# A change to a kernel

A Trainium2 kernel in raw Bass. Each change is traced through the code before it is run; then its result is given, and at the end why.

## The inputs

From the reference program:

~~~python
D_MODEL = 1024
BATCH = 1
SEQ = 1024
DEPTH = 2
N_MIXERS = 2
RMS_EPS = 1e-6
ROPE_THETA = 10000.0
Q_BLOCK = 128
MAX_POS_OFFSET = 4096
DA_HEADS = 8
DA_QK_DIM = 64
DA_V_DIM = 2 * DA_QK_DIM
DA_WIDTH = DA_HEADS * DA_V_DIM
MLA_HEADS = 8
MLA_Q_LORA = 384
MLA_KV_LORA = 256
MLA_NOPE = 128
MLA_ROPE = 64
MLA_V = 128
MLA_WIDTH = MLA_HEADS * MLA_V
MLA_IN = MLA_Q_LORA + MLA_KV_LORA + MLA_ROPE + MLA_WIDTH
DEPTH_2 = 1
HEAD_DIM = 64
A_GROUPS = 4
A_WIDTH = A_GROUPS * HEAD_DIM
CHUNK = 128
B_HEADS = 6
B_WIDTH = B_HEADS * HEAD_DIM
DIL_PAIRS = ((128, 1), (512, 4), (2048, 16))
C_HEADS_PER_GROUP = 2
C_GROUPS = len(DIL_PAIRS)
C_HEADS = C_GROUPS * C_HEADS_PER_GROUP
C_WIDTH = C_HEADS * HEAD_DIM
C_DILATIONS = tuple(d for (w, d) in DIL_PAIRS for _ in range(C_HEADS_PER_GROUP))
N_OFFSETS = DIL_PAIRS[0][0] // DIL_PAIRS[0][1] + 1
MIX_WIDTH = A_WIDTH + B_WIDTH + C_WIDTH
IN_WIDTH = 2 * A_WIDTH + 3 * B_WIDTH + 3 * C_WIDTH
D_FF = 2816
CONV_WIDTH = 3
EPS = 1e-6
def setup_inputs(seed=0):
    out = dict(first_inputs(seed))
    for name, value in second_inputs(seed + 1).items():
        if name != "x":
            out[name + "_2"] = value
    return out
def setup_inputs(seed=0):
    import zlib
    import numpy as np
    out = dict(_drawn_inputs(seed))
    spreads = {}
    factors = {'norm_g0': 5.215,
     'lam_q1': 125.824,
     'lam_k1': 64.0,
     'lam_q2': 8.0,
     'lam_k2': 8.0,
     'subln_g': 5.964,
     'ada_b1': 4.129,
     'norm_g1': 8.0,
     'q_a_norm_g': 8.0,
     'kv_a_norm_g': 8.0,
     'g_sgu_2': 5.542,
     'conv_b_2': 4.265,
     'b_sp_2': 2.851}
    for name, (base, spread) in spreads.items():
        noise = np.random.default_rng([zlib.crc32(name.encode()), seed]).standard_normal(out[name].shape)
        drawn = base * np.exp(spread * noise) if base else spread * noise
        out[name] = __import__('jax').numpy.asarray(drawn.astype(out[name].dtype))
    for name, factor in factors.items():
        out[name] = (out[name] * factor).astype(out[name].dtype)
    return out
~~~

## The kernel

This version passes the check below. Parts that the changes do not touch are left out, as marked.

~~~python
import math
from contextlib import ExitStack
import numpy as np
import concourse.bass as bass
from concourse import mybir
F32 = mybir.dt.float32
F32R = mybir.dt.float32r
I32 = mybir.dt.int32
ALU = mybir.AluOpType
ACT = mybir.ActivationFunctionType
AX = mybir.AxisListType
P = 128
# ... lines 13 to 43 left out
    before = (127 - c < r).astype(np.float32)
# ... lines 45 to 55 left out
def _build(nc, A, out, consts, ctx):
# ... lines 57 to 123 left out
    blocks, before, neg_before, causal = (masks[:, i * P:(i + 1) * P] for i in range(4))
# ... lines 125 to 347 left out
    def rope_sign_of_sin(e, turn):
        e.wait_ge(s["rope"], 3 * turn + 3)
        e.tensor_scalar(sin_t, sin_t, rope_sign, None, ALU.mult)
        e.drain()
    def rope_tables_scalar(e, turn):
        e.wait_ge(s["rope"], 3 * turn + 1)
        e.activation(sin_t, sin_t, ACT.Sin).then_inc(s["rope"], 1)
        e.activation(cos_t, cos_t, ACT.Sin).then_inc(s["rope"], 1)
# ... lines 356 to 380 left out
    def scalar_tables(e):
        shift_rows_scalar(e, 0)
        rope_tables_scalar(e, 0)
# ... lines 384 to 940 left out
    def diff_attention(early_parts):
# ... lines 942 to 1478 left out
        def vector(e):
# ... lines 1480 to 1482 left out
            rope_sign_of_sin(e, 0)
# ... lines 1484 to 2001 left out
                elif more:
                    dve_max(e, t.next(), 0)
                if q == 0 and prev is not None:
                    dve_gate(e, prev, 1)
                if q == 0 and more:
                    dve_weights(e, t)
                if q == 4:
                    dve_gate(e, t, 0)
                if q == 2 and wanted(t, BEFORE[1], more):
                    dve_set(e, t, BEFORE[1])
                if q == 2 and more and not t.odd:
                    dve_rope(e, 1, 2 * t.half + 2)
                if q == 5 and more and t.odd:
                    dve_rope(e, 0, 2 * t.half + 3)
                if q not in (1, 2) and wanted(t, BEFORE.get(q), more):
                    dve_set(e, t, BEFORE[q])
                if wanted(t, AFTER.get(q), more):
                    dve_set(e, t, AFTER[q])
                if not more:
                    dve_early(e, early_parts[0], q)
        def vector(e):
            e.sem_inc(gt, 1)
            t0 = Head(0, 0, 0)
            for name in INIT:
                dve_set(e, t0, name, True)
                if name == "Q1":
                    e.drain()
                    dve_rope(e, 0, 1)
            dve_max(e, t0, 0)
            dve_head(e, t0, None)
            with e.Fori(0, 3) as it:
                dve_head(e, Head(2 * it + 1, it, 1), Head(2 * it, it, 0))
                dve_head(e, Head(2 * it + 2, it + 1, 0), Head(2 * it + 1, it, 1))
            dve_head(e, Head(7, 3, 1), Head(6, 3, 0), False)
            dve_gate(e, Head(7, 3, 1), 1)
            for k in range(5, 7):
                early_parts[0].g_low(e, k)
        return dict(sync=sync, tensor=tensor, scalar=scalar, vector=vector, pj=(pj, 56), gated=(gt, 17),
                    first_high=lambda e: act_weights(e, Head(0, 0, 0), True),
                    first_low=lambda e: dve_weights(e, Head(0, 0, 0), True))
    A_W = 256
    B_AT, C_AT, QKV = 2 * A_W, 2 * A_W + 3 * 384, 384
    def spatial_gating(slots_free, halves):
        R = Region(*MIXING)
        VG, UG, SQv, Rv, BSP = R(2, S), R(2, S), R(2, S), R(2, S), R(2, S)
        VTOK, WSP, WT = R(NT, A_W), R(4, P), R(4, P)
        full, fb = slot_full, arrivals(2, 2)
        base = new_tiles(4)
        ld = in_ld[6]
        pj, act, ss, rr, vn, wm = (sem("sg_" + n) for n in ("proj", "act", "sumsq", "rstd", "v_normed", "w_masked"))
        trw, trv, tev, mix, fin = (sem("sg_" + n) for n in ("trw", "trv", "tr_out", "mixed", "done"))
        C = [A_W, A_W + P, 0, P]
        def parts_of(i):
            return (next_split, split[0], split[1], split[0])[i]
        def load(e, i):
            wait(e, s["ws_low"], base + i - 1)
            e.dma_start(raw[i % 2], w_cols("w_in_2", C[i], P)).then_inc(full[i % 2], 16)
        def first_sync(e):
            for i in range(4):
                load(e, i)
        def sync(e):
            e.wait_ge(halves.ready[0], halves.ready[1] + 2 * NT)
            e.wait_ge(s["x_kept"], 64)
            e.dma_start(WSP, A["w_sp_2"].rearrange("g t s -> t g s")).then_inc(ld, 16)
            for g in range(4):
                for n in range(NT):
                    e.dma_start(BSP[64 * (g % 2):64 * (g % 2) + 64, g // 2, n * P:(n + 1) * P],
                                A["b_sp_2"][g:g + 1, :].to_broadcast([64, P])).then_inc(ld, 16)
        def tensor(e):
            e.wait_ge(s["ws_low"], base + 2)
            pe_two_tiles(e, halves, 0, pj)
            for i in range(2, 4):
                e.wait_ge(s["ws_low"], base + i + 1)
                for h in range(2):
                    for k in range(NT):
                        last = mm3(e, banks(2 * i + h), parts_of(i), k, H2, slice(h * HALF, (h + 1) * HALF),
                                   k == 0, k == NT - 1)
                last.then_inc(pj, 1)
            for i in range(2):
                e.wait_ge(act, i + 1)
# ... lines 2082 to 2092 stand in the diff
                    if i == 1 and n == 4:
                        e.wait_ge(tev, 1)
                    bk = (5, 6, 7, 4)[2 * i + n // 4]
                    last = e.transpose(banks(bk)[:, (n % 4) * P:(n % 4 + 1) * P], VG[:, i, n * P:(n + 1) * P], ident)
                    if n % 4 == 3:
                        last.then_inc(trv, 1)
            for i in range(2):
                e.wait_ge(tev, 5)
                for n in range(NT):
                    for g in range(2):
                        last = e.matmul(banks(2 * i + n // 4)[64 * g:64 * g + 64, (n % 4) * P:(n % 4 + 1) * P],
                                        VTOK[:, n, i * P + 64 * g:i * P + 64 * g + 64], WT[:, 2 * i + g, :],
                                        start=True, stop=True)
                last.then_inc(mix, 1)
        def high(e, i):
            split_high(e, raw[i % 2], parts_of(i), (full[i % 2], fb[i % 2] + 16 * (i // 2) + 16),
                       (pj, i - 1) if i > 2 else slots_free[i])
        def first_high(e):
            high(e, 0)
        def first_low(e):
            low(e, 0)
        def low(e, i):
            split_low(e, raw[i % 2], parts_of(i), base + i)
        def scalar(e):
            e.wait_ge(s["x_kept"], 64)
            for i in range(4):
                e.wait_ge(pj, i + 1)
                if i == 1:
                    high(e, 3)
                dst = VG[:, i, :] if i < 2 else UG[:, i - 2, :]
                last = e.activation(dst, banks(2 * i, 2), ACT.Gelu_apprx_tanh)
                if i < 2:
# ... lines 2125 to 2131 stand in the diff
                e.activation(Rv[:, i, :], banks(2 * i, 2), ACT.Ln, bias=eps_c, scale=1.0 / 64)
                e.drain()
# ... lines 2134 to 2139 stand in the diff
                             banks((5, 6, 7, 4)[i]).rearrange("p (a b) -> p a b", a=4), ACT.Copy).then_inc(tev, 1)
        def vector(e):
            low(e, 3)
            e.drain()
            rope_angles(e, 1, posi2, ang2, tn2, tr2)
            rope_sign_of_sin(e, 1)
            e.wait_ge(s["mask_ld"], 16)
            e.wait_ge(ld, 16 * 34)
            for g in range(4):
                last = e.tensor_tensor(WSP[:, g, :], WSP[:, g, :], causal, ALU.mult)
            last.then_inc(wm, 1)
            for i in range(2):
                e.wait_ge(rr, i + 1)
                e.scalar_tensor_tensor(VG[:, i, :], VG[:, i, :], col("g_sgu_2", i), Rv[:, i, :], ALU.mult, ALU.mult)\
                 .then_inc(vn, 1)
            for i in range(2):
                e.wait_ge(mix, i + 1)
                e.tensor_tensor(BSP[:, i, :], BSP[:, i, :], banks(2 * i, 2), ALU.add)
                e.drain()
                e.tensor_tensor(G[:, i, :], BSP[:, i, :], UG[:, i, :], ALU.mult).then_inc(fin, 1)
        return dict(sync=sync, tensor=tensor, scalar=scalar, vector=vector, pj=pj, fin=fin,
                    first_sync=first_sync, first_high=first_high, first_low=first_low,
                    highs=[lambda e, i=i: high(e, i) for i in (1, 2)],
                    lows_of=[lambda e, i=i: low(e, i) for i in (1, 2)])
    MX = Region(*MIXING)
    QB, KB = [MX(S), MX(S)], [MX(S), MX(S)]
    VR, VB = MX(S), MX(NT, P)
    RAWC, SWC = G[:, 7, 0:HALF], G[:, 7, HALF:S]
    mixing_rest = [tuple(p) for p in MX.pieces]
    IDR, BANDR, PAIRSR = (rounded(name, masks_at + at * P, n * P)
                          for name, at, n in (("ident_rounded", 8, 1), ("band_rounded", 9, 2), ("pairs_rounded", 11, 1)))
    PJ = 4
    mp_pj, mp_read = sem("mix_proj"), sem("mix_proj_read")
    mp_swapped, mp_roped = sem("mix_swapped"), sem("mix_roped")
    DIL = (1, 4, 16)
    def mix_columns(p, i):
        return (B_AT if p < 3 else C_AT) + i * QKV + (p % 3) * P
    def mix_sync(e):
        for p in range(6):
            for i in range(3):
                e.wait_ge(s["ws_low"], mp_base if p == 0 else mp_base + 3 * p + i - 2)
                if p == 0 and i == 2:
                    e.wait_ge(s["rope"], 6)
                e.dma_start(raw[i], w_cols("w_in_2", mix_columns(p, i), P)).then_inc(mp_full[i], 16)
    def mix_split_high(e, p, i, first=None):
        split_high(e, raw[i], split[i], (mp_full[i], mp_fb[i] + 16 * p + 16),
                   first if p == 0 else (mp_pj, 6 * p + 2 * i - 4))
    def mix_split_low(e, p, i):
        split_low(e, raw[i], split[i], mp_base + 3 * p + i)
    def mix_chunk(e, p, c, parts=(0, 1)):
        if parts[0] == 0:
            if c % 2 == 0:
                e.wait_ge(s["ws_low"], mp_base + 3 * p + c // 2 + 1)
            wait(e, mp_read, 6 * p + c)
        for k in range(parts[0] * NT // 2, (parts[-1] + 1) * NT // 2):
            last = mm3(e, banks(PJ), split[c // 2], k, H2, slice((c % 2) * HALF, (c % 2 + 1) * HALF),
                       k == 0, k == NT - 1)
        if parts[-1] == 1:
            last.then_inc(mp_pj, 1)
    def dilated(x, t, n):
        d = DIL[t]
        return x.rearrange("p (r j) -> p j r", r=d)[:, n * HALF // d:(n + 1) * HALF // d, :]
    def natural(x, t):
        return x.rearrange("p (j r) -> p j r", r=DIL[t])
    def mix_read(e, p, c):
        e.wait_ge(mp_pj, 6 * p + c + 1)
        n = c % 2
        if p < 3:
            if c < 2:
                last = e.activation(QB[p % 2][:, n * HALF:(n + 1) * HALF], banks(PJ), ACT.Copy)
            else:
                dst = KB[p % 2] if c < 4 else VR
                last = e.activation(dst[:, (1 - n) * HALF:(2 - n) * HALF], banks(PJ)[:, ::-1], ACT.Copy)
            last.then_inc(mp_read, 1)
        elif c < 4:
            wait(e, mp_roped, 4 * (p - 3) + c)
            e.activation(RAWC, banks(PJ), ACT.Copy).then_inc(mp_read, 1)
            e.drain()
            for i in range(4):
                last = e.activation(SWC[32 * i:32 * i + 32, :], RAWC[32 * (i ^ 1):32 * (i ^ 1) + 32, :], ACT.Copy)
            last.then_inc(mp_swapped, 1)
        else:
            e.activation(dilated(VR, p - 3, n), natural(banks(PJ), p - 3), ACT.Copy).then_inc(mp_read, 1)
    def mix_rope(e, p, c):
        n, t = c % 2, p - 3
        hs = slice(n * HALF, (n + 1) * HALF)
        dst = dilated((QB if c < 2 else KB)[p % 2], t, n)
        e.wait_ge(mp_swapped, 4 * t + c + 1)
        e.tensor_tensor(dst, natural(RAWC, t), natural(cos_t[:, hs], t), ALU.mult)
        e.tensor_tensor(SWC, SWC, sin_t[:, hs], ALU.mult)
        e.drain()
        e.tensor_tensor(dst, dst, natural(SWC, t), ALU.add).then_inc(mp_roped, 1)
    def stick_breaking(prev):
        R = Region(*mixing_rest)
        NEG = rounded("mask_rounded", R.at(P), P)
        ST = [R(2, HALF + 1) for _ in range(2)]
        BW = [R(2, HALF) for _ in range(3)]
        PT = [R(2, 4, P) for _ in range(2)]
# ... lines 2238 to 3127 left out
~~~

## The check

Each version is built for the chip and then run in the instruction-level simulator with its race detector on. The run must end, and the outputs must be finite and agree with the reference within bounds. A version can fail by a data race, a semaphore race, a deadlock, NaN or inf, wrong values, a read of memory that it has not written, or a refusal by the build. The simulator fills memory that was never written with NaN and refuses most reads of bytes that still belong to an earlier tile.

## Change 1, to the kernel above

~~~diff
--- before.py
+++ after.py
@@ -2082,11 +2082,12 @@
                 for h in range(2):
                     last = e.matmul(banks(2 * i + h), blocks, SQv[:, i, h * HALF:(h + 1) * HALF], start=True, stop=True)
                 last.then_inc(ss, 1)
-            e.wait_ge(act, 4)
+            e.wait_ge(act, 3)
             e.wait_ge(wm, 1)
             for g in range(4):
                 last = e.transpose(banks(4)[:, g * P:(g + 1) * P], WSP[:, g, :], ident)
             last.then_inc(trw, 1)
+            e.wait_ge(act, 4)
             for i in range(2):
                 e.wait_ge(vn, i + 1)
                 for n in range(NT):
@@ -2125,7 +2126,6 @@
                     e.drain()
                     last = e.activation(SQv[:, i, :], dst, ACT.Square)
                 last.then_inc(act, 1)
-            rope_tables_scalar(e, 1)
             exp_and_log(e)
             for i in range(2):
                 e.wait_ge(ss, i + 1)
@@ -2134,6 +2134,7 @@
                 e.activation(Rv[:, i, :], Rv[:, i, :], ACT.Exp, scale=-0.5).then_inc(rr, 1)
             e.wait_ge(trw, 1)
             e.activation(sq_of(WT), banks(4), ACT.Copy).then_inc(tev, 1)
+            rope_tables_scalar(e, 1)
             for i in range(4):
                 e.wait_ge(trv, i + 1)
                 e.activation(VTOK[:, 4 * (i % 2):4 * (i % 2) + 4, (i // 2) * P:(i // 2 + 1) * P],
~~~

### Trace

1. The hunks in order.
   - Hunk 1, `tensor`: the wait before the four `WSP` transposes into bank 4 falls from `act` 4 to `act` 3. A wait on `act` 4 is added after `trw`, before the `VG` transposes.
   - Hunk 2, `scalar`: `rope_tables_scalar(e, 1)` is removed between the Gelu loop and `exp_and_log(e)`. It touches `sin_t`, `cos_t` and the semaphore `s["rope"]`.
   - Hunk 3, `scalar`: the same call is inserted after the copy of bank 4 into `WT`, hence after `e.wait_ge(trw, 1)`, and before the `trv` loop.

2. Hunk 1: is bank 4 free at `act` 3? The projections fill `banks(2 * i + h)`, so i = 2 uses banks 4 and 5, and i = 3 uses banks 6 and 7. ScalarE reads `banks(2 * i, 2)` and ends each trip with `last.then_inc(act, 1)`. For i = 0, 1 `last` is the Square; for i = 2, 3 it is the Gelu. The third increment is therefore attached to the Gelu that reads banks 4 and 5. The Trainium skill's PSUM page says that engine-attached updates fire on instruction completion, so `act` 3 means bank 4 has been read. The i = 3 Gelu may still run, but on banks 6 and 7, which are different banks from 4. No collision.

3. Do the later transposes keep their guard? They write `(5, 6, 7, 4)[2 * i + n // 4]`. Trip i = 0, n = 0..3 writes bank 5, n = 4..7 bank 6; i = 1, n = 0..3 bank 7, n = 4..7 bank 4. Banks 6 and 7 need the i = 3 Gelu to be finished: the new `e.wait_ge(act, 4)` stands before this loop. Bank 4 is reused only behind `e.wait_ge(tev, 1)`, which is the `WT` copy. The squares' sums go to banks 0 to 3, behind `act` 1 and 2. Hunk 1 holds.

4. Hunks 2 and 3: which waits travel with the call? `rope_tables_scalar(e, 1)` waits for `s["rope"]` at 3 * 1 + 1 = 4, then its two Sin activations raise the semaphore to 5 and 6. Turn 0 uses values 1, then 2 and 3, and `rope_sign_of_sin(e, 0)` waits for 3. The body of `rope_angles` is left out; the numbering leaves it one increment per turn (to 1 and to 4), with the two Sin increments supplying the rest.

5. Who needs `s["rope"]` at 6? `rope_sign_of_sin(e, 1)` waits for 3 * 1 + 3 = 6. In this block's `vector`, it is the fourth call: `low(e, 3)`, drain, `rope_angles(e, 1, ...)`, `rope_sign_of_sin(e, 1)`. Only afterwards come the waits on `mask_ld` and `ld`, the four `WSP` multiplications by `causal`, and `last.then_inc(wm, 1)`. `mix_sync` also waits for 6 at p = 0, i = 2.

6. Can ScalarE reach the Sins without `wm`? Its order is now: four Gelus, `exp_and_log`, Ln and Exp for i = 0, 1 (waits `ss` 1 and 2, raises `rr` to 2), then `e.wait_ge(trw, 1)`, the `WT` copy, then the Sins. `trw` is raised only by the fourth `WSP` transpose on TensorE, which stands behind `e.wait_ge(wm, 1)`. `wm` is raised only by VectorE's fourth masking multiplication.

7. Running it with values. TensorE: `act` 3 passes, then it stands at `wm` >= 1 with `wm` = 0. ScalarE: `act` = 4, `ss` = 2, `rr` = 2, then it stands at `trw` >= 1 with `trw` = 0. VectorE: after the angles `rope` = 4, and it stands at `rope` >= 6. The increments to 5 and 6 are behind ScalarE's wait. The cycle is VectorE -> Sins on ScalarE -> `trw` on TensorE -> `wm` on VectorE. Each engine runs its own stream and waits in program order, so nothing later can slip ahead.

8. Could the removed position have been neutral? Before the change the Sins came after `act` 4 and needed only `rope` 4 from VectorE, which precedes VectorE's wait for 6; that route had no cycle. Relaxing `act` 4 to 3 does not affect the new one, because `wm` is still required. `sin_t` and `cos_t` gain no unordered access: the sign multiplication still follows value 6, and so does the third load of `mix_sync`.

9. Weighing. The bank 4 transposes are guarded. The three-engine cycle is independent of timing and comes at the first and only pass through this block; no wrong value or race precedes it. The one unseen part is the body of `rope_angles`, whose count the constants 1, 3, 4 and 6 fix. The forecast is a deadlock with `rope` at 4, `wm` at 0 and `trw` at 0.

Verdict before the run: it deadlocks (chance of passing: 2 in 100).

### Result

The version deadlocked.

~~~text
DeadlockException: Deadlock detected!
simulate(): machine quiescent with 22 timeline(s) still parked — deadlock:
  core 0 I-12177: parked on SemWait { wait: SyncWait { sync_type: semaphore, id: 220, ant_name: Some("sg_w_masked"), wait_mode: sem_ge_imm, wait_value: Some(1), wait_reg: None }, receive_overhead_ns: 29 }
  core 0 I-16272: parked on SemWait { wait: SyncWait { sync_type: semaphore, id: 96, ant_name: Some("barrier_Pool_Activation_PE_DVE_SP_gather"), wait_mode: sem_ge_imm, wait_value: Some(4), wait_reg: None }, receive_overhead_ns: 8 }
  core 0 I-2320: parked on SemWait { wait: SyncWait { sync_type: semaphore, id: 221, ant_name: Some("sg_trw"), wait_mode: sem_ge_imm, wait_value: Some(1), wait_reg: None }, receive_overhead_ns: 8 }
[cut]
~~~

## Trying a fix

Step 7 found this cycle: `sg_w_masked` >= 1 (I-12177) is TensorE's `wm` wait, `sg_trw` >= 1 (I-2320) ScalarE's. The cut message shows no `rope` wait. The Sins must precede `trw`; directly after the `Exp` loop they need only `ss`, already raised without `wm`.

~~~diff
--- before.py
+++ after.py
@@ -2133,7 +2133,7 @@
                 e.drain()
                 e.activation(Rv[:, i, :], Rv[:, i, :], ACT.Exp, scale=-0.5).then_inc(rr, 1)
+            rope_tables_scalar(e, 1)
             e.wait_ge(trw, 1)
             e.activation(sq_of(WT), banks(4), ACT.Copy).then_inc(tev, 1)
-            rope_tables_scalar(e, 1)
             for i in range(4):
                 e.wait_ge(trv, i + 1)
~~~

The Sins now need `rope` 4 and the finished `Exp` loop. TensorE raises `ss` to 2 before it waits for `wm`, so `rope` reaches 6, VectorE masks `WSP`, and `trw` follows. They still follow the Ln and Exp activations, and both `act` waits stay. No count or buffer changes. The remaining risk is a fault hidden by the deadlock, such as around bank 4 after `act` 3, whose guards were recounted in steps 2 and 3. Chance of passing: 94 in 100.

The patched version passed the check.

The run confirms the cycle is cured; the patched version was not run on a chip. "The Sins must precede `trw`" holds only for VectorE's order as printed: moving `rope_sign_of_sin(e, 1)` below the `wm` increment would also break this cycle by the printed waits. That the Sins "need only `ss`" leaves out `rope` 4, and that VectorE raises `rope` to 4 rests on the left-out body of `rope_angles`. The bank 4 risk is void: `wm` follows all four Gelus, as it did before the change, so `act` 3 opens no overlap. Running the Sins after the `WT` copy is given up.

## Why change 1 failed

Each engine runs its waits in program order, so a wait placed ahead of its own cause closes a cycle; the printed code gives this one. Before the change, the Sins stood ahead of every wait that depends on `wm`, which protected VectorE's wait for `rope` 6. A chip would hang as well: the Trainium skill's hang-debugging page names an unsatisfiable set of semaphore waits as a cause.

The trace in hindsight. The forecast was right: step 6 found the chain and step 7 closed the cycle. Step 9 goes too far in calling the body of `rope_angles` the one unseen part: the bodies of `exp_and_log`, `split_low` and `pe_two_tiles` are left out too. Step 4 rests on the left-out body of `rope_angles`, so "`rope` = 4" in step 7 is inferred and not printed in the message; the cycle needs only that the two Sins supply the last increments up to 6. The patched version keeps hunk 1, but its pass does not test `act` 3 alone as the guard of bank 4: `wm` waits for Sins that follow the Gelu of i = 3. Steps 2 and 3 rest on the printed banks and waits.

To carry over. When a call that raises a semaphore is moved below a wait on its engine, follow that wait back through the other engines and check that none of them first waits for the moved increments.
